# A change to a kernel

A Trainium2 kernel in Tile for eight cores. Each change is traced through the code before it is run; then its result is given, and at the end why.

## The inputs

From the reference program:

~~~python
D_MODEL = 1024
BATCH = 1
SEQ = 2048
DEPTH = 1
CHUNK = 64
N_META = 16
D_CONV = D_MODEL // 2
N_SB_HEADS = 8
SB_HEAD_DIM = 64
D_SB = N_SB_HEADS * SB_HEAD_DIM
D_MIX = D_CONV + D_SB
CONV_WIDTH = 31
Q_BLOCK = 128
D_IN_PROJ = 3 * D_CONV + 4 * D_SB
RMS_EPS = 1e-6
LN_EPS = 1e-5
kernel_name = "hymba_conformer_stickbreaking_trunk"
_drawn_inputs = setup_float32
def setup_float32(seed: int = 0) -> dict:
    key = jax.random.key(0)
    ks = jax.random.split(key, 12)
    f32 = jnp.float32
    nrm = lambda k, shape, s: jax.random.normal(k, shape, f32) * s
    return {
        "x": nrm(ks[0], (BATCH, SEQ, D_MODEL), 1.0),
        "meta_tokens": nrm(ks[1], (N_META, D_MODEL), 1.0),
        "pre_norm_g": 1.0 + nrm(ks[2], (DEPTH, D_MODEL), 0.02),
        "post_norm_g": 1.0 + nrm(ks[3], (DEPTH, D_MODEL), 0.02),
        "w_in": nrm(ks[4], (DEPTH, D_MODEL, D_IN_PROJ), D_MODEL ** -0.5),
        "conv_w": nrm(ks[5], (DEPTH, CONV_WIDTH, D_CONV), CONV_WIDTH ** -0.5),
        "conv_b": nrm(ks[6], (DEPTH, D_CONV), 0.02),
        "conv_ln_g": 1.0 + nrm(ks[7], (DEPTH, D_CONV), 0.02),
        "conv_ln_b": nrm(ks[8], (DEPTH, D_CONV), 0.02),
        "w_pw2": nrm(ks[9], (DEPTH, D_CONV, D_CONV), D_CONV ** -0.5),
        "b_pw2": nrm(ks[10], (DEPTH, D_CONV), 0.02),
        "w_out": nrm(ks[11], (DEPTH, D_MIX, D_MODEL), D_MIX ** -0.5),
    }
def setup_float32(seed=0):
    import zlib
    import numpy as np
    out = dict(_drawn_inputs(seed))
    spreads = {}
    factors = {'post_norm_g': 4.248,
     'conv_b': 3.023,
     'conv_ln_g': 4.783,
     'conv_ln_b': 5.923,
     'b_pw2': 3.341}
    for name, (base, spread) in spreads.items():
        noise = np.random.default_rng([zlib.crc32(name.encode()), seed]).standard_normal(out[name].shape)
        drawn = base * np.exp(spread * noise) if base else spread * noise
        out[name] = __import__('jax').numpy.asarray(drawn.astype(out[name].dtype))
    for name, factor in factors.items():
        out[name] = (out[name] * factor).astype(out[name].dtype)
    return out
def setup_inputs():
    return {k: jnp.asarray(v).astype(jnp.bfloat16) for k, v in setup_float32(0).items()}
~~~

## The kernel

This version passes the check below.

~~~python
import ml_dtypes
import numpy as np
import concourse.bass as bass
from concourse import mybir
DT = mybir.dt
ALU = mybir.AluOpType
AF = mybir.ActivationFunctionType
BF = DT.bfloat16
F32 = DT.float32
GROUPS = [list(range(8))]
NB = 16
A_BLKS = 8
B1 = 4
B2 = 3
KPAD = 128
def input_shard_spec():
    return {}
def _bf(a):
    return np.asarray(a, dtype=np.float32).astype(ml_dtypes.bfloat16)
def _consts():
    ident = np.eye(128, dtype=np.float32)
    q = np.arange(128)[:, None]
    k = np.arange(128)[None, :]
    neg = np.where(k < q, 0.0, -30000.0).astype(np.float32)
    m32 = (np.arange(128)[:, None] % 32 == np.arange(32)[None, :]).astype(np.float32)
    ones = np.full((128, 128), 1.0 / 512.0, np.float32)
    cst = np.concatenate([ident, neg, m32, ones], axis=1)
    sel = np.zeros((8, 76, 76), np.float32)
    for r in range(8):
        sel[r] = np.eye(76)
        if r == 0:
            sel[r, 0:30, 0:30] = 0
            for j in range(16):
                sel[r, 60 + j, 14 + j] = 1.0
    return _bf(cst), _bf(sel.reshape(8 * 76, 76))
def kernel(tc, ins, outs):
    nc = tc.nc
    out = outs[0]
    out2 = out[0]
    x = ins["x"][0]
    w_in = ins["w_in"][0]
    cst_np, sel_np = _consts()
    cst_d = nc.inline_tensor(cst_np, name="cst_tab")
    sel_d = nc.inline_tensor(sel_np, name="sel_tab")
    pid = nc.sync.partition_id()
    pidv = nc.vector.partition_id()
    pida = nc.scalar.partition_id()
    from contextlib import ExitStack
    es = ExitStack()
    P1 = es.enter_context(tc.tile_pool(name="const", bufs=1))
    W3 = es.enter_context(tc.tile_pool(name="work", bufs=3))
    W2 = es.enter_context(tc.tile_pool(name="work2", bufs=2))
    PZ = es.enter_context(tc.tile_pool(name="pz", bufs=2, space=bass.MemoryType.PSUM))
    PT = es.enter_context(tc.tile_pool(name="pt", bufs=2, space=bass.MemoryType.PSUM))
    PM = es.enter_context(tc.tile_pool(name="pm", bufs=3, space=bass.MemoryType.PSUM))
    PO = es.enter_context(tc.tile_pool(name="po", bufs=1, space=bass.MemoryType.PSUM))
    ET = mybir.EngineType
    es.enter_context(tc.manual_schedule(engines={ET.PE, ET.Activation, ET.DVE}))
    es.enter_context(nc.allow_non_contiguous_dma(reason="small strided loads"))
    def t1(shape, dt, name, tag=None):
        return P1.tile(shape, dt, name=name, tag=tag or name)
    def after(d, first):
        tc.add_manual_dep(d.ins, first.ins.name, mybir.DependencyInfo(mybir.DependencyClass.Sync, mybir.DependencyReason.DATA), reason="dma order")
    umT = t1([128, 8, 128], BF, "umT")
    nc.gpsimd.memset(umT[:], 0.0)
    warm = t1([1, 8], F32, "warm")
    nc.vector.memset(warm[:], 0.0)
    nc.scalar.activation(out=warm[:], in_=warm[:], func=AF.Sigmoid)
    xo = t1([128, 2, 1024], BF, "xo")
    hm = t1([76, 1024], BF, "hm", "T3")
    xv = x.rearrange("(b r p) d -> p r b d", b=2, r=8, p=128)
    nc.sync.dma_start(out=xo[:, 0, :], in_=xv[:, bass.ds(pid, 1), 0, :].rearrange("p r d -> p (r d)"))
    nc.sync.dma_start(out=xo[:, 1, :], in_=xv[:, bass.ds(pid, 1), 1, :].rearrange("p r d -> p (r d)"))
    nc.sync.dma_start(out=hm[0:30, :], in_=x[bass.ds((pid * 128 + 2018) % 2048, 30), :])
    nc.sync.dma_start(out=hm[30:60, :], in_=x[bass.ds(pid * 128 + 994, 30), :])
    cst = t1([128, 416], BF, "cst")
    nc.scalar.dma_start(out=cst[:], in_=cst_d[:, :])
    ident = cst[:, 0:128]
    negm = cst[:, 128:256]
    m32 = cst[:, 256:288]
    ones = cst[:, 288:416]
    vrow = t1([24, 128], BF, "vrow")
    nc.scalar.dma_start(out=vrow[0:8, :], in_=ins["pre_norm_g"][0].rearrange("(a p) -> a p", p=128))
    nc.gpsimd.dma_start(out=hm[60:76, :], in_=ins["meta_tokens"][:, :])
    for j, nm in enumerate(("conv_b", "conv_ln_g", "conv_ln_b", "b_pw2")):
        nc.gpsimd.dma_start(out=vrow[8 + 4 * j:12 + 4 * j, :], in_=ins[nm][0].rearrange("(a p) -> a p", p=128))
    wnat = t1([31, 512], BF, "wnat")
    nc.gpsimd.dma_start(out=wnat[:], in_=ins["conv_w"][0])
    wglu = t1([128, 8, 1536], BF, "wglu", "G")
    wv_ = w_in.rearrange("(k p) n -> p k n", p=128)
    wqkvg = t1([128, 8, 256], BF, "wqkvg")
    for j in range(4):
        q, i = (nc.sync, pid) if j < 2 else (nc.scalar, pida)
        q.dma_start(out=wqkvg[:, :, 64 * j:64 * j + 64], in_=wv_[:, :, bass.ds(i * 64 + 1536 + 512 * j, 64)])
    sel = t1([76, 76], BF, "sel")
    nc.sync.dma_start(out=sel[:], in_=sel_d[bass.ds(pid * 76, 76), :])
    nc.sync.dma_start(out=wglu[:, :, 512:768], in_=wv_[:, :, 512:768])
    wpw2 = t1([128, 4, 512], BF, "wpw2")
    pgb = t1([128, 1024], BF, "pgb")
    pgb2 = t1([128, 512], BF, "pgb2")
    xrB = t1([128, 2, 512], BF, "xrB")
    xrC = t1([128, 1024], BF, "xrC")
    def late_loads(first):
        after(nc.sync.dma_start(out=wpw2[:], in_=ins["w_pw2"][0].rearrange("(k p) n -> p k n", p=128)), first)
        after(nc.sync.dma_start(out=pgb[:], in_=ins["post_norm_g"][0:1, :].to_broadcast([128, 1024])), first)
        for h in range(2):
            after(nc.sync.dma_start(out=pgb2[64 * h:64 * h + 64, :], in_=ins["post_norm_g"][0:1, 512 * h:512 * h + 512].to_broadcast([64, 512])), first)
        for b in range(NB - A_BLKS):
            for h in range(2):
                p, c = 64 * h + 16 * (b % 4), b // 4
                after(nc.sync.dma_start(out=xrB[p:p + 16, c, :], in_=x[bass.ds(pid * 16 + 128 * (A_BLKS + b), 16), 512 * h:512 * h + 512]), first)
        after(nc.sync.dma_start(out=xrC[:], in_=x[128 * 15:2048, :]), first)
    vec = t1([128, 24], F32, "vec")
    g8 = t1([128, 8], F32, "g8")
    convb, lng, lnb, bpw = (vec[:, 8 + 4 * j:12 + 4 * j] for j in range(4))
    vps = PM.tile([128, 8], BF, name="vps", tag="m")
    nc.tensor.transpose(vps[:, :], vrow[0:8, :], ident[0:8, 0:8])
    nc.scalar.activation(out=g8[:], in_=vps[:], func=AF.Copy, scale=32.0)
    mhalf = t1([128, 4], F32, "mhalf")
    nc.gpsimd.memset(mhalf[:], -0.5)
    ss = t1([128, 5], F32, "ss")
    rs = t1([128, 3], F32, "rs")
    un = t1([128, 2, 1024], BF, "un", "T1")
    junkh = t1([128, 1024], BF, "junkh", "T5")
    def rstd(c, m, s2=None):
        a2 = 1024e-6 if s2 is None else ss[0:m, s2:s2 + 1]
        nc.vector.tensor_scalar(out=rs[0:m, c:c + 1], in0=ss[0:m, c:c + 1], scalar1=a2, scalar2=None if s2 is None else 1024e-6, op0=ALU.add, **({} if s2 is None else {"op1": ALU.add}))
        return nc.gpsimd.tensor_tensor(out=rs[0:m, c:c + 1], in0=rs[0:m, c:c + 1], in1=mhalf[0:m, 0:1], op=ALU.pow)
    uh = t1([76, 1024], BF, "uh", "T4")
    for b in range(2):
        nc.scalar.activation(out=un[:, b, 0:512], in_=xo[:, b, 0:512], func=AF.Square, accum_out=ss[:, b:b + 1])
        nc.vector.scalar_tensor_tensor(out=un[:, b, 512:1024], in0=xo[:, b, 512:1024], scalar=1.0, in1=xo[:, b, 512:1024], op0=ALU.mult, op1=ALU.mult, accum_out=ss[:, 3 + b:4 + b])
        rstd(b, 128, 3 + b)
    nc.scalar.activation(out=junkh[0:76, :], in_=hm[:], func=AF.Square, accum_out=ss[0:76, 2:3])
    nc.vector.tensor_scalar(out=un[:, 0, :], in0=xo[:, 0, :], scalar1=rs[:, 0:1], scalar2=None, op0=ALU.mult)
    nc.vector.tensor_scalar(out=un[:, 1, :], in0=xo[:, 1, :], scalar1=rs[:, 1:2], scalar2=None, op0=ALU.mult)
    rs_done = rstd(2, 76)
    def late_pool(inst):
        after(inst, rs_done)
    uT = t1([128, 2, 8, 128], BF, "uT")
    uall = [t1([128, 8, 1024], BF, f"uall{b}") for b in range(2)]
    uT_done, uT_act = {}, {}
    def norm_t(b):
        pt = PT.tile([128, 8, 128], BF, name="pt", tag="pt")
        pt2 = PM.tile([128, 8, 128], BF, name="pt2", tag="m")
        for k in range(8):
            nc.tensor.transpose((pt if k < 5 else pt2)[:, k, :], un[:, b, 128 * k:128 * k + 128], ident)
        uT_done[b] = nc.vector.tensor_tensor(out=uT[:, b, 0:5, :], in0=pt[:, 0:5, :], in1=g8[:, 0:5].unsqueeze(2).to_broadcast([128, 5, 128]), op=ALU.mult)
        for k in range(5, 8):
            uT_act[b] = nc.scalar.activation(out=uT[:, b, k, :], in_=pt2[:, k, :], func=AF.Copy, scale=g8[:, k:k + 1])
    def gather_u(b):
        with tc.collective(replica_groups=GROUPS, shared_outs=[uall[b][:]], sems=1, stream=f"u{b}") as cc:
            inc = cc.remote_dma_broadcast_einops(uall[b][:], uT[:, b, :, :].rearrange("p k t -> p (k t)"), remote_sem=cc.sems[0], repeat="R p f -> S p R f")
            cc.wait_inc(cc.sems[0], inc, acquire=[uall[b][:]])
    def load_glu(lo, hi, *firsts):
        d = nc.sync.dma_start(out=wglu[:, :, lo:hi], in_=wv_[:, :, lo:hi])
        for f in firsts:
            after(d, f)
        return d
    norm_t(0)
    gather_u(0)
    nc.vector.tensor_scalar(out=uh[:], in0=hm[:], scalar1=rs[0:76, 2:3], scalar2=None, op0=ALU.mult)
    norm_t(1)
    load_b = load_glu(768, 1024, uT_done[0], uT_act[0])
    load_glu(0, 512, uT_done[0], uT_act[0])
    mark = nc.gpsimd.memset(uall[1][0:1, 0, 0:8], 0.0)
    after(mark, load_b)
    gather_u(1)
    uav = [uall[b][:].rearrange("p r (k t) -> p r k t", k=8) for b in range(2)]
    def pe_warm(n):
        wm = PZ.tile([128, 512], F32, name="wm", tag="z")
        for _ in range(n):
            nc.tensor.matmul(wm[:, 0:256], ident, cst[:, 0:256], start=True, stop=True)
    pe_warm(6)
    ph = PM.tile([128, 8, 60], F32, name="ph", tag="m")
    pm = PM.tile([128, 8, 16], F32, name="pm", tag="m")
    for k in range(8):
        nc.tensor.matmul(ph[:, k, :], uh[:, 128 * k:128 * k + 128], sel[:, 0:60], start=True, stop=True)
        nc.tensor.matmul(pm[:, k, :], uh[:, 128 * k:128 * k + 128], sel[:, 60:76], start=True, stop=True)
    uhT = t1([128, 8, 60], BF, "uhT")
    nc.vector.tensor_tensor(out=uhT[:], in0=ph[:], in1=g8[:].unsqueeze(2).to_broadcast([128, 8, 60]), op=ALU.mult)
    nc.vector.tensor_tensor(out=umT[:, :, 112:128], in0=pm[:], in1=g8[:].unsqueeze(2).to_broadcast([128, 8, 16]), op=ALU.mult)
    xs = t1([128, 4, 2, 160], BF, "xs")
    late_pool(nc.gpsimd.memset(xs[:, :, :, 158:160], 0.0))
    sgb = t1([128, 4, 2, 158], BF, "sgb")
    X = t1([128, 4, 1280], BF, "X", "X")
    def glu_mm(half, cb):
        pg = PM.tile([128, 2, 158], F32, name="pg", tag="m")
        ws = [wglu[:, k, half + 128 * cb: half + 128 * cb + 128] for k in range(8)]
        for k in range(8):
            nc.tensor.matmul(pg[:, :, 30:158], ws[k], uT[:, :, k, :], start=(k == 0), stop=False, skip_group_check=True)
            if k == 4:
                yield pg
        for k in range(8):
            nc.tensor.matmul(pg[:, :, 0:30], ws[k], uhT[:, k, :].rearrange("p (s t) -> p s t", s=2), start=False, stop=(k == 7), skip_group_check=True)
    def glu_b():
        for cb in range(4):
            for pg in glu_mm(512, cb):
                pass
            nc.scalar.activation(out=sgb[:, cb, :, :], in_=pg[:], func=AF.Sigmoid)
            yield
    def glu_a():
        pg = None
        for cb in range(5):
            if cb:
                last = nc.vector.tensor_tensor(out=xs[:, cb - 1, :, 0:158], in0=pg[:], in1=sgb[:, cb - 1, :, :], op=ALU.mult)
            if cb < 4:
                for pg in glu_mm(0, cb):
                    yield
                yield
        xf = xs[:].rearrange("p c s t -> p (c s t)")
        for r in range(4):
            for g in range(4):
                q = nc.gpsimd if g == 0 or (g == 1 and r < 2) else nc.sync
                q.dma_start(out=X[32 * r:32 * r + 32, g, 0:1276], in_=xf[32 * g:32 * g + 32, r:r + 1276])
        late_loads(last)
        yield
    GB = glu_b()
    next(GB)
    wrep = t1([31, 16, 4, 32], BF, "wrep", "T2")
    late_pool(nc.gpsimd.tensor_copy(wrep[:], wnat[:].rearrange("p (g c) -> p g c", c=32).unsqueeze(2).to_broadcast([31, 16, 4, 32])))
    wps = PM.tile([128, 16, 32], F32, name="wps", tag="m")
    for g in range(16):
        nc.tensor.matmul(wps[:, g, :], wrep[:, g, :, :].rearrange("p f c -> p (f c)"), ident[0:31, 0:32], start=True, stop=True)
    wsel = t1([128, 16, 8], BF, "wsel")
    for r in range(4):
        nc.vector.tensor_copy(wsel[32 * r:32 * r + 32, :, :], wps[32 * r:32 * r + 32, :, :].rearrange("p g (d f) -> p g d f", f=4)[:, :, :, r])
    WD = t1([128, 128, 32], BF, "WD", "WD")
    for c in range(4):
        nc.gpsimd.tensor_tensor(out=WD[:, 32 * c:32 * c + 32, :], in0=wsel[:].rearrange("p g d -> p (g d)")[:, 32 * c:32 * c + 32].unsqueeze(2).to_broadcast([128, 32, 32]),
                                in1=m32.unsqueeze(1).to_broadcast([128, 32, 32]), op=ALU.mult)
    vps2 = PM.tile([128, 24], BF, name="vps2", tag="m")
    nc.tensor.transpose(vps2[:, :], vrow[:], ident[0:24, 0:24])
    nc.scalar.copy(vec[:, 8:24], vps2[:, 8:24])
    qk = t1([128, 2048], BF, "qk")
    kT = t1([128, KPAD + 2048], BF, "kT")
    after(nc.gpsimd.memset(kT[64:128, :], 0.0), uT_done[1])
    vv = t1([128, 17, 64], BF, "vv")
    gs = t1([128, 16, 64], BF, "gs")
    next(GB)
    pkm = PM.tile([128, 16], F32, name="pkm", tag="m")
    for k in range(8):
        nc.tensor.matmul(pkm[0:64, :], wqkvg[:, k, 64:128], umT[:, k, 112:128], start=(k == 0), stop=(k == 7))
    nc.vector.tensor_copy(kT[0:64, 112:128], pkm[0:64, :])
    pvm = PM.tile([128, 64], F32, name="pvm", tag="m")
    for k in range(8):
        nc.tensor.matmul(pvm[:], umT[:, k, :], wqkvg[:, k, 128:192], start=(k == 0), stop=(k == 7))
    nc.vector.tensor_copy(vv[:, 0, :], pvm[:])
    proj_done = {}
    def proj(j):
        b, r0 = j // 2, 4 * (j % 2)
        pq = PM.tile([128, 512], F32, name="pq", tag="m")
        for k in range(8):
            nc.tensor.matmul(pq[:], wqkvg[:, k, 0:128], uav[b][:, r0:r0 + 4, k, :], start=(k == 0), stop=(k == 7))
            if k % 2 == 1:
                yield
        nc.scalar.copy(kT[0:64, KPAD + 512 * j:KPAD + 512 * j + 512], pq[64:128, :])
        proj_done[j] = nc.scalar.copy(qk[:, 512 * j:512 * j + 512], pq[:])
        pv = PM.tile([128, 4, 128], F32, name="pv", tag="m")
        for i in range(4):
            for k in range(8):
                nc.tensor.matmul(pv[:, i, :], uav[b][:, r0 + i, k, :], wqkvg[:, k, 128:256], start=(k == 0), stop=(k == 7))
            yield
        nc.scalar.copy(vv[:, 1 + 4 * j:5 + 4 * j, :], pv[:, :, 0:64])
        sg = W2.tile([128, 4, 64], F32, name="sg")
        nc.scalar.activation(out=sg[:], in_=pv[:, :, 64:128], func=AF.Sigmoid)
        nc.vector.tensor_tensor(out=gs[:, 4 * j:4 * j + 4, :], in0=pv[:, :, 64:128], in1=sg[:], op=ALU.mult)
        yield
    NA = 3
    abufs = []
    for i in range(NA):
        ab = t1([128, KPAD + 2048], BF, f"ab{i}")
        late_pool(nc.gpsimd.memset(ab[:, 0:112], 0.0))
        abufs.append(ab)
    PB = [t1([128, 2072], F32, f"PB{i}") for i in range(2)]
    for pb_ in PB:
        late_pool(nc.gpsimd.memset(pb_[:, 2064:2065], 1.0))
    sA = t1([64, 8, 128], BF, "sA")
    sB1 = t1([64, 8, B1 * 16], BF, "sB1")
    sB2 = t1([64, 8, 64], BF, "sB2")
    late_pool(nc.gpsimd.memset(sB2[:], 0.0))
    fold = t1([128, 2, 64], F32, "fold")
    for h in range(2):
        late_pool(nc.gpsimd.tensor_tensor(out=fold[:, h, :], in0=ident[:, 0:64], in1=ident[:, 64:128], op=ALU.add))
    sC = t1([16, 4, 128], BF, "sC")
    rA = t1([128, 4, 128], BF, "rA")
    rB1 = t1([128, 4, B1 * 16], BF, "rB1")
    rB2 = t1([128, 4, 64], BF, "rB2")
    rC = t1([128, 4, 128], BF, "rC")
    def chunks(i):
        n = i + 1
        res = []
        while n > 0:
            if n > 4:
                c = 4
            elif n == 4:
                c = 2
            else:
                c = n
            res.append(c)
            n -= c
        return res
    class Chunk:
        pass
    seq = []
    for i in range(NB):
        hi = KPAD + 128 * (i + 1)
        cl = chunks(i)
        done = 0
        for ci, n in enumerate(cl):
            c = Chunk()
            c.i, c.first, c.last, c.hi = i, ci == 0, ci == len(cl) - 1, hi
            c.lo_b = hi - 128 * n
            c.lo = c.lo_b - 16 if c.last else c.lo_b
            c.w = c.hi - c.lo
            c.base = KPAD + 128 * (i + 1) - 2064
            c.b0 = c.lo_b // 128 - (1 if c.last else 0)
            c.nb = n + (1 if c.last else 0)
            c.j0, done = done, done + c.nb
            seq.append(c)
            hi = c.lo_b
    ob = PO.tile([128, 512], F32, name="ob")
    oblk = [ob[:, 64 * i:64 * i + 64] for i in range(2)]
    def st_z(c):
        z = PZ.tile([128, 512], F32, name="z", tag="z")
        nc.tensor.matmul(z[:, 0:c.w], qk[:, 128 * c.i:128 * c.i + 128], kT[:, c.lo:c.hi], start=True, stop=not c.first, skip_group_check=True)
        if c.first:
            nc.tensor.matmul(z[:, c.w - 128:c.w], ident, negm, start=False, stop=True, skip_group_check=True)
        c.s = W3.tile([128, 512], F32, name="s")
        nc.scalar.activation(out=c.s[:, 0:c.w], in_=z[:, 0:c.w], func=AF.Sigmoid, scale=-0.125)
    def st_scan(c):
        ab, Pb = abufs[c.i % NA], PB[c.i % 2]
        a0, a1 = c.lo - c.base, c.hi - c.base
        s = c.s
        nc.vector.tensor_tensor_scan(out=Pb[:, a0:a1][:, ::-1], data0=s[:, 0:c.w][:, ::-1], data1=s[:, 0:c.w][:, ::-1],
                                     initial=(1.0 if c.first else Pb[:, a1:a1 + 1]), op0=ALU.mult, op1=ALU.bypass)
        (nc.vector if c is seq[-1] else nc.gpsimd).tensor_tensor(out=ab[:, c.lo:c.hi], in0=Pb[:, a0 + 1:a1 + 1], in1=Pb[:, a0:a1], op=ALU.subtract)
    sb_done = {}
    def st_T(c, dn):
        ab = abufs[c.i % NA] if c else None
        pt = PT.tile([128, 8, 128], BF, name="pt", tag="pt")
        if c:
            for j in range(c.nb):
                nc.tensor.transpose(pt[:, j, :], ab[:, 128 * (c.b0 + j):128 * (c.b0 + j) + 128], ident)
        if dn:
            i = dn.i
            if i < 15:
                ps = pt[0:64, 7, :]
                pe_last = nc.tensor.transpose(ps, dn.so[:], ident)
            else:
                ps = pt[0:16, 4:8, :]
                for q in range(4):
                    pe_last = nc.tensor.transpose(ps[:, q, :], dn.so[:, 16 * q:16 * q + 16], ident)
        if c:
            c.aT = W3.tile([128, 5, 128], BF, name="aT")
            ev = nc.scalar.copy(c.aT[:, 0:c.nb, :], pt[:, 0:c.nb, :])
            if dn:
                after(ev, pe_last)
        if dn:
            if i < A_BLKS:
                nc.scalar.copy(sA[:, i, :], ps)
            elif i < 15:
                b, sB = (i - A_BLKS, sB1) if i < A_BLKS + B1 else (i - A_BLKS - B1, sB2)
                sb_done[i] = nc.scalar.copy(sB[:, :, 16 * b:16 * b + 16], ps.rearrange("d (s t) -> d s t", t=16))
            else:
                nc.scalar.copy(sC[:], ps)
    so_done = {}
    def st_av(c):
        o = oblk[c.i % 2]
        for j in range(c.nb):
            mm = nc.tensor.matmul(o, c.aT[:, j, :], vv[:, c.b0 + j, :], start=(c.j0 + j == 0), stop=(c.last and j == c.nb - 1), skip_group_check=True)
            if c.j0 + j == 0 and c.i:
                after(mm, so_done[c.i - 1])
    def st_so(c):
        i = c.i
        c.so = W2.tile([128, 64], BF, name="so")
        so_done[i] = nc.vector.tensor_tensor(out=c.so[:], in0=oblk[i % 2], in1=gs[:, i, :], op=ALU.mult)
    sent = {}
    def exch(dst, src, stream, rearrange=None, repeat=None, sizes=None, first=None):
        with tc.collective(replica_groups=GROUPS, shared_outs=[dst], sems=1, stream=stream) as cc:
            (recv,) = cc.sems
            inc = cc.remote_dma_broadcast_einops(dst, src, remote_sem=recv, rearrange=rearrange, repeat=repeat, sizes=sizes)
            sent[stream] = cc.last_trigger
            if first is not None:
                tc.add_manual_dep(cc.last_trigger.ins, first.ins.name, mybir.DependencyInfo(mybir.DependencyClass.NoSync, mybir.DependencyReason.DATA), reason="send order")
            cc.wait_inc(recv, inc, acquire=[dst])
    cT = t1([128, 2, 4, 128], BF, "cT")
    call = t1([128, 8, 512], BF, "call", "WD")
    def conv_path():
        yy = t1([128, 4, 2, 256], BF, "yy", "T1")
        pc = None
        for cb in range(5):
            if cb:
                nc.scalar.activation(out=yy[:, cb - 1, 0, :], in_=pc[:].rearrange("p s t -> p (s t)"), func=AF.Identity, bias=convb[:, cb - 1:cb])
                nc.scalar.activation(out=yy[:, cb - 1, 1, :], in_=pc[:].rearrange("p s t -> p (s t)"), func=AF.Square, bias=convb[:, cb - 1:cb])
            if cb == 4:
                break
            pc = PM.tile([128, 2, 128], F32, name="pc", tag="m")
            for d in range(8):
                for g in range(4):
                    nc.tensor.matmul(pc[32 * g:32 * g + 32, :, :], WD[:, (cb * 4 + g) * 8 + d, :],
                                     X[:, g, 320 * cb:320 * cb + 320].rearrange("p (s t) -> p s t", s=2)[:, :, 4 * d:4 * d + 128], start=(d == 0), stop=(d == 7),
                                     tile_position=(0, 32 * g), skip_group_check=True)
                if d % 4 == 3:
                    yield
        yield
        pst = PM.tile([128, 2, 256], F32, name="pst", tag="m")
        for cb in range(4):
            nc.tensor.matmul(pst[:].rearrange("p a t -> p (a t)"), ones, yy[:, cb, :, :].rearrange("p a t -> p (a t)"), start=(cb == 0), stop=(cb == 3))
        yield
        mu2 = t1([128, 2, 256], F32, "mu2")
        mub = t1([128, 256], BF, "mub")
        nc.scalar.activation(out=mu2[:, 0, :], in_=pst[:, 0, :], func=AF.Square)
        mu_done = nc.scalar.copy(mub[:], pst[:, 0, :])
        after(nc.vector.tensor_tensor(out=mu2[:, 1, :], in0=pst[:, 1, :], in1=mu2[:, 0, :], op=ALU.subtract), mu_done)
        yield
        vd = t1([128, 2], F32, "vd")
        vj = t1([128, 128], BF, "vj")
        for sg_ in range(2):
            nc.vector.scalar_tensor_tensor(out=vj[:], in0=mu2[:, 1, 128 * sg_:128 * sg_ + 128], scalar=0.0, in1=ident, op0=ALU.max, op1=ALU.mult, accum_out=vd[:, sg_:sg_ + 1])
        vr = t1([128, 2], F32, "vr")
        nc.vector.tensor_scalar(out=vr[:], in0=vd[:], scalar1=1e-5, scalar2=None, op0=ALU.add)
        nc.gpsimd.tensor_tensor(out=vr[:], in0=vr[:], in1=mhalf[:, 0:2], op=ALU.pow)
        yn = t1([128, 4, 256], BF, "yn", "T2")
        yn2 = t1([128, 4, 256], BF, "yn2", "T3")
        sl = t1([128, 4, 256], BF, "sl", "T4")
        lin = t1([128, 4, 256], BF, "lin", "T5")
        cs = t1([128, 4, 256], BF, "cs")
        dd = t1([128, 2, 128], BF, "dd")
        rb = t1([128, 256], BF, "rb")
        nc.vector.tensor_tensor(out=yn[:], in0=yy[:, :, 0, :], in1=mub[:].unsqueeze(1).to_broadcast([128, 4, 256]), op=ALU.subtract)
        yield
        for sg_ in range(2):
            nc.vector.tensor_scalar(out=dd[:, sg_, :], in0=ident, scalar1=vr[:, sg_:sg_ + 1], scalar2=512.0, op0=ALU.mult, op1=ALU.mult)
        yield
        prl = PM.tile([128, 256], F32, name="prl", tag="m")
        nc.tensor.matmul(prl[:], ones, dd[:].rearrange("p s t -> p (s t)"), start=True, stop=True)
        nc.scalar.copy(rb[:], prl[:])
        yield
        nc.vector.tensor_tensor(out=yn2[:], in0=yn[:], in1=rb[:].unsqueeze(1).to_broadcast([128, 4, 256]), op=ALU.mult)
        yield
        for h in range(3):
            if h:
                nc.vector.tensor_tensor(out=cs[:, 2 * h - 2:2 * h, :], in0=lin[:, 2 * h - 2:2 * h, :], in1=sl[:, 2 * h - 2:2 * h, :], op=ALU.mult)
            if h < 2:
                for cb in (2 * h, 2 * h + 1):
                    nc.scalar.activation(out=sl[:, cb, :], in_=yn2[:, cb, :], func=AF.Sigmoid, scale=lng[:, cb:cb + 1], bias=lnb[:, cb:cb + 1])
                    nc.vector.tensor_scalar(out=lin[:, cb, :], in0=yn2[:, cb, :], scalar1=lng[:, cb:cb + 1], scalar2=lnb[:, cb:cb + 1], op0=ALU.mult, op1=ALU.add)
            yield
        pp = None
        for co in range(5):
            if co:
                nc.vector.scalar_tensor_tensor(out=cT[:, :, co - 1, :], in0=pp[:], scalar=bpw[:, co - 1:co], in1=gate[:, co - 1, :, :], op0=ALU.add, op1=ALU.mult)
            if co == 4:
                break
            pp = PM.tile([128, 2, 128], F32, name="pp", tag="m")
            for k in range(4):
                nc.tensor.matmul(pp[:], wpw2[:, k, 128 * co:128 * co + 128], cs[:, k, :], start=(k == 0), stop=(k == 3))
            yield
        exch(call[:], cT[:, 1, :, :].rearrange("p c t -> p (c t)"), "c", repeat="R p f -> S p R f")
        yield
    gate = t1([128, 4, 2, 128], BF, "gate")
    def gate_path():
        pg = None
        for cb in range(5):
            if cb:
                sg = W2.tile([128, 2, 128], F32, name="sgt")
                nc.scalar.activation(out=sg[:], in_=pg[:], func=AF.Sigmoid)
                nc.vector.tensor_tensor(out=gate[:, cb - 1, :, :], in0=pg[:], in1=sg[:], op=ALU.mult)
            if cb == 4:
                break
            pg = PM.tile([128, 2, 128], F32, name="pgt", tag="m")
            for k in range(8):
                nc.tensor.matmul(pg[:], wglu[:, k, 1024 + 128 * cb:1024 + 128 * cb + 128], uT[:, :, k, :], start=(k == 0), stop=(k == 7))
                if k % 4 == 3:
                    yield
        nc.sync.dma_start(out=woc, in_=ins["w_out"][0, 0:512, :].rearrange("(k p) n -> p k n", p=128))
        wosv = ins["w_out"][0, 512:1024, :].rearrange("(h q l) n -> h l q n", h=8, q=4, l=16)
        for h in range(8):
            nc.sync.dma_start(out=wos[16 * h:16 * h + 16, :, :], in_=wosv[h])
        yield
    def outproj(cl, rs_, xres, y, res, tail):
        pz = [PM.tile([128, 512], F32, name="po", tag="m") for _ in range(2)]
        for k in range(4):
            for h in range(2):
                nc.tensor.matmul(pz[h][:], cl(k), woc[:, k, 512 * h:512 * h + 512], start=(k == 0), stop=False)
                if tail or h:
                    yield
        sq = W2.tile([128, 2], F32, name="sq")
        tt = W2.tile([128, 1024], BF, name="tt")
        r = W2.tile([128, 1], F32, name="rr")
        def square(h):
            return nc.scalar.activation(out=tt[:, 512 * h:512 * h + 512], in_=pz[h][:], func=AF.Square, scale=1.0 / 32, accum_out=sq[:, h:h + 1])
        def scaled(h):
            return nc.vector.tensor_tensor(out=tg[:, 512 * h:512 * h + 512], in0=pz[h][:], in1=pgb[:, 512 * h:512 * h + 512], op=ALU.mult)
        if tail:
            tg = t1([128, 1024], BF, "tg", "T1")
        for h in range(2):
            for k in range(4):
                nc.tensor.matmul(pz[h][:], rs_[:, k, :], wos[:, k, 512 * h:512 * h + 512], start=False, stop=(k == 3))
                if k % 2 and not tail:
                    yield
            done = square(h)
            if tail and h == 0:
                after(scaled(0), done)
        yield
        nc.vector.tensor_scalar(out=r[:], in0=sq[:, 0:1], scalar1=sq[:, 1:2], scalar2=1e-6, op0=ALU.add, op1=ALU.add)
        nc.gpsimd.tensor_tensor(out=r[:], in0=r[:], in1=mhalf[:, 0:1], op=ALU.pow)
        yield
        if tail:
            scaled(1)
            nc.scalar.activation(out=tt[:, 512:1024], in_=tg[:, 512:1024], func=AF.Copy, scale=r[:, 0:1])
            nc.vector.scalar_tensor_tensor(out=tt[:, 0:512], in0=tg[:, 0:512], scalar=r[:, 0:1], in1=xres[:, 0:512], op0=ALU.mult, op1=ALU.add)
            res(tt, 0)
            nc.vector.tensor_tensor(out=tt[:, 512:1024], in0=tt[:, 512:1024], in1=xres[:, 512:1024], op=ALU.add)
            res(tt, 1)
        else:
            for h in range(2):
                nc.scalar.activation(out=tt[:, 512 * h:512 * h + 512], in_=pz[h][:], func=AF.Copy, scale=r[:, 0:1])
            yield
            nc.vector.tensor_tensor(out=tt[:, 0:512], in0=tt[:, 0:512], in1=pgb[:, 0:512], op=ALU.mult)
            for h in range(2):
                c = slice(512 * h, 512 * h + 512)
                if h:
                    yield
                    nc.vector.tensor_tensor(out=tt[:, c], in0=tt[:, c], in1=pgb[:, c], op=ALU.mult)
                nc.vector.tensor_tensor(out=y[:, c], in0=tt[:, c], in1=xres[:, c], op=ALU.add)
        yield
    def outproj_b(cl, rs_, xres, y, tail):
        pz = PM.tile([128, 512], F32, name="po", tag="m")
        for k in range(4):
            for h in range(2):
                nc.tensor.matmul(pz[64 * h:64 * h + 64, :], cl(k), woc[:, k, 512 * h:512 * h + 512], start=(k == 0), stop=False, tile_position=(0, 64 * h), skip_group_check=True)
            if k % 2 == 1:
                yield
        for k in range(4):
            for h in range(2):
                nc.tensor.matmul(pz[64 * h:64 * h + 64, :], rs_[:, k, :], wos[:, k, 512 * h:512 * h + 512], start=False, stop=(k == 3), tile_position=(0, 64 * h), skip_group_check=True)
            if k % 2 == 1:
                yield
        sq = W2.tile([128, 2], F32, name="sq")
        tt = W2.tile([128, 512], BF, name="tt")
        r = W2.tile([128, 1], F32, name="rr")
        nc.scalar.activation(out=tt[:], in_=pz[:], func=AF.Square, scale=1.0 / 32, accum_out=sq[:, 0:1])
        yield
        pf = (PZ if tail else PM).tile([128, 512], F32, name="pf", tag="z" if tail else "m")[:, 0:1]
        nc.tensor.matmul(pf, fold[:].rearrange("p h t -> p (h t)"), sq[:, 0:1], start=True, stop=True)
        nc.vector.tensor_scalar(out=r[:], in0=pf, scalar1=1e-6, scalar2=None, op0=ALU.add)
        nc.gpsimd.tensor_tensor(out=r[:], in0=r[:], in1=mhalf[:, 0:1], op=ALU.pow)
        yield
        if tail:
            nc.vector.tensor_tensor(out=tt[:], in0=pz[:], in1=pgb2[:], op=ALU.mult)
            nc.vector.scalar_tensor_tensor(out=y[:], in0=tt[:], scalar=r[:, 0:1], in1=xres, op0=ALU.mult, op1=ALU.add)
        else:
            nc.scalar.activation(out=tt[:], in_=pz[:], func=AF.Copy, scale=r[:, 0:1])
            yield
            nc.vector.tensor_tensor(out=tt[:], in0=tt[:], in1=pgb2[:], op=ALU.mult)
            nc.vector.tensor_tensor(out=y[:], in0=tt[:], in1=xres, op=ALU.add)
        yield
    yA = t1([128, 1024], BF, "yA")
    yB1 = t1([128, 512], BF, "yB1", "T3")
    yB2 = t1([128, 512], BF, "yB2", "T5")
    yAall_ = t1([128, 8, 1024], BF, "yAall_", "uall0")
    yBall_ = t1([128, B1 + B2, 1024], BF, "yBall_", "uall1")
    yAall = yAall_[:]
    yB1all, yB2all = yBall_[:, 0:B1, :], yBall_[:, B1:B1 + B2, :]
    cB = t1([128, 4, 8, 16], BF, "cB")
    callv = call[:].rearrange("p r (c t) -> p r c t", c=4)
    wo = t1([128, 8, 1024], BF, "wo", "G")
    woc, wos = wo[:, 0:4, :], wo[:, 4:8, :]
    def drain(g):
        for _ in g:
            pass
    def copy_c():
        nc.vector.tensor_copy(cB[:], callv[:, :, :, bass.ds(pidv * 16, 16)].rearrange("p b c t -> p c b t"))
        yield
    def send_a():
        exch(rA[:], sA[:].rearrange("d s t -> d (s t)"), "s", rearrange="R (q l) (S f) -> S (R l) q f", sizes={"q": 4, "l": 16})
        yield
    def send_b(r, sb):
        exch(r[:], sb[:].rearrange("d s t -> d (s t)"), "s", rearrange="R (q l) (S f) -> S (R l) q f", sizes={"q": 4, "l": 16})
        yield
    def send_c():
        exch(rC[:].rearrange("p q t -> p (q t)"), sC[:].rearrange("l q t -> l (q t)"), "s", repeat="R l f -> S (R l) f")
        yield
    def halves(t):
        return [t[:, :, 512 * h:512 * h + 512] for h in range(2)]
    def send_y(name, yall, parts, rows, repeat, sizes=None, joint=False, behind=None):
        rows = rows.rearrange("(b p) d -> p b d", p=128)
        if joint:
            with tc.collective(replica_groups=GROUPS, shared_outs=[yall], sems=1, stream=f"{name}0") as cc:
                inc = sum(cc.remote_dma_broadcast_einops(d, s_, remote_sem=cc.sems[0], repeat=repeat, sizes=sizes) for d, s_ in zip(halves(yall), parts))
                cc.wait_inc(cc.sems[0], inc, acquire=[yall])
            yield
            for h in range(2):
                st = nc.sync.dma_start(out=halves(rows)[h], in_=halves(yall)[h])
                if h:
                    after(st, sb_done[A_BLKS + B1 + B2 - 1])
            yield
            return
        for h in range(2):
            exch(halves(yall)[h], parts[h], f"{name}{h}", repeat=repeat, sizes=sizes, first=sent.get(behind))
            if h == 0:
                yield
        for h in range(2):
            nc.sync.dma_start(out=halves(rows)[h], in_=halves(yall)[h])
        yield
    def send_yb(yall, y, b0, n, **kw):
        return send_y(f"yb{b0}_", yall, [y[64 * h:64 * h + 16 * n, :] for h in range(2)], out2[128 * b0:128 * (b0 + n), :], "R (b t) f -> S (R t) b f", {"b": n, "t": 16}, **kw)
    def store_c(y, h):
        nc.scalar.dma_start(out=out2[1920:2048, 512 * h:512 * h + 512], in_=y[:, 512 * h:512 * h + 512])
    P = [proj(j) for j in range(4)]
    GA, GT, CV = glu_a(), gate_path(), conv_path()
    OA = outproj(lambda k: cT[:, 0, k, :], rA[:], xo[:, 0, :], yA, None, False)
    OB1 = outproj_b(lambda k: cB[:, k, 0:4, :].rearrange("p b t -> p (b t)"), rB1[:], xrB[:, 0, :], yB1, False)
    OB2 = outproj_b(lambda k: cB[:, k, 4:8, :].rearrange("p b t -> p (b t)"), rB2[:], xrB[:, 1, :], yB2, True)
    OC = outproj(lambda k: callv[:, 7, k, :], rC[:], xrC[:], None, store_c, True)
    CC, SA, SB1, SB2, SC, SYA = copy_c(), send_a(), send_b(rB1, sB1), send_b(rB2, sB2), send_c(), send_y("ya", yAall, [yA[:, 512 * h:512 * h + 512] for h in range(2)], out2[0:1024, :], "R p f -> S p R f", behind="s")
    SYB1, SYB2 = send_yb(yB1all, yB1, A_BLKS, B1, joint=True), send_yb(yB2all, yB2, A_BLKS + B1, B2, behind="s")
    plan = {}
    def at(g, *ticks):
        for t in ticks:
            plan.setdefault(t, []).append(g)
    early = {}
    def pre(g, *ticks):
        for t in ticks:
            early.setdefault(t, []).append(g)
    at(GB, 0, 0, 0)
    at(GA, 0, 0, 0, 0, 1, 1, 1, 1, 2)
    at(P[1], 1, 2, 2, 2, 3, 3, 3, 4, 4)
    at(P[2], 4, 4, 5, 5, 5, 6, 6, 6, 7)
    at(CV, 7, 7, 7, 8, 8, 8, 9, 9, 9)
    at(CV, *range(10, 19))
    at(GT, 10, 11, 11, 12, 12, 13, 13, 14, 14)
    at(P[3], 15, 15, 16, 16, 17, 17, 18, 18, 19)
    at(SA, 18)
    at(CV, 19, 20, 21, 22, 23)
    at(OA, 22, 23, 24, 24, 25, 25, 26, 26, 27)
    pre(OA, 28, 30, 31, 32)
    at(CC, 27)
    at(SB1, 31)
    at(SYA, 31, 32)
    at(OB1, 29, 30, 34, 35, 35)
    pre(OB1, 37, 38, 39)
    at(SYB1, 39, 43)
    at(OB2, 38, 39)
    at(SB2, 43)
    at(OC, 43, 43, 44)
    at(OB2, 46, 47, 47)
    at(SC, 48)
    at(OB2, 48)
    at(OC, 48, 48, 48, 48, 48)
    at(OB2, 49)
    at(SYB2, 50, 50)
    at(OC, 51, 52, 53, 54)
    LAG = 3
    pe_warm(8)
    drain(P[0])
    load_glu(1024, 1536, proj_done[0])
    nch = len(seq)
    for t in range(nch + LAG + 3):
        cur, told, vold, dn = (seq[t - d] if 0 <= t - d < nch else None for d in (0, LAG, LAG + 1, LAG + 2))
        dn = dn if dn and dn.last else None
        if cur:
            st_z(cur)
        if vold and t <= nch:
            st_av(vold)
        if told or dn:
            st_T(told, dn)
        if vold and t > nch:
            st_av(vold)
        if vold and vold.last:
            st_so(vold)
        for g in early.pop(t, ()):
            next(g, None)
        if cur:
            st_scan(cur)
        for g in plan.pop(t, ()):
            next(g, None)
    for t in sorted({*plan, *early}):
        for g in early.get(t, []) + plan.get(t, []):
            next(g, None)
    for g in [*P, GB, GA, GT, CV, CC, OA, OB1, OB2, OC, SA, SB1, SB2, SC, SYA, SYB1, SYB2]:
        assert next(g, None) is None
    es.close()
~~~

## The check

Each version is built for the chip and then run in the instruction-level simulator with its race detector on. The run must end, and the outputs must be finite and agree with the reference within bounds. A version can fail by a data race, a semaphore race, a deadlock, NaN or inf, wrong values, a read of memory that it has not written, or a refusal by the build. The simulator fills memory that was never written with NaN and refuses most reads of bytes that still belong to an earlier tile. Tile gives a tile its slot at its first write; tiles of one tag take their slots in the order in which the code first writes them, while other ready work may be reordered; a deadlock over slots is found when the kernel is built. The race detector takes semaphore waits and drains, with what follows from them, as order. Queue order serves between TensorE's matmuls and transposes, except in the row-tile case below; on another engine it does not order a compute instruction's write after an earlier compute instruction's read, whatever the distance. It also counts as data races, when nothing orders them, two engines on one PSUM bank and 32-partition quadrant, reads included; two matmuls from different row tiles of one tiling mode into one bank and quadrant; and two Pool instructions in which different Q7 cores both read or both write the same 16 partitions, the cores being counted from each operand's start partition. A wait on an engine's compute instruction covers its earlier compute instructions. Most reads of SBUF or PSUM bytes last written under another tensor's name are refused, padding included.

## Change 1, to the kernel above

~~~diff
--- before.py
+++ after.py
@@ -282,7 +282,8 @@
     fold = t1([128, 2, 64], F32, "fold")
     for h in range(2):
         late_pool(nc.gpsimd.tensor_tensor(out=fold[:, h, :], in0=ident[:, 0:64], in1=ident[:, 64:128], op=ALU.add))
-    sC = t1([16, 4, 128], BF, "sC")
+    sC = t1([64, 128], BF, "sC")
+    gsT = t1([64, 3, 128], BF, "gsT")
     rA = t1([128, 4, 128], BF, "rA")
     rB1 = t1([128, 4, B1 * 16], BF, "rB1")
     rB2 = t1([128, 4, 64], BF, "rB2")
@@ -321,6 +322,8 @@
             hi = c.lo_b
     ob = PO.tile([128, 512], F32, name="ob")
     oblk = [ob[:, 64 * i:64 * i + 64] for i in range(2)]
+    TB = {A_BLKS + B1 - 1: 0, A_BLKS + B1 + B2 - 1: 1, NB - 1: 2}
+    oT = {i: ob[0:64, 128 + 128 * n:256 + 128 * n] for i, n in TB.items()}
     def st_z(c):
         z = PZ.tile([128, 512], F32, name="z", tag="z")
         nc.tensor.matmul(z[:, 0:c.w], qk[:, 128 * c.i:128 * c.i + 128], kT[:, c.lo:c.hi], start=True, stop=not c.first, skip_group_check=True)
@@ -335,7 +338,6 @@
         nc.vector.tensor_tensor_scan(out=Pb[:, a0:a1][:, ::-1], data0=s[:, 0:c.w][:, ::-1], data1=s[:, 0:c.w][:, ::-1],
                                      initial=(1.0 if c.first else Pb[:, a1:a1 + 1]), op0=ALU.mult, op1=ALU.bypass)
         (nc.vector if c is seq[-1] else nc.gpsimd).tensor_tensor(out=ab[:, c.lo:c.hi], in0=Pb[:, a0 + 1:a1 + 1], in1=Pb[:, a0:a1], op=ALU.subtract)
-    sb_done = {}
     def st_T(c, dn):
         ab = abufs[c.i % NA] if c else None
         pt = PT.tile([128, 8, 128], BF, name="pt", tag="pt")
@@ -344,13 +346,8 @@
                 nc.tensor.transpose(pt[:, j, :], ab[:, 128 * (c.b0 + j):128 * (c.b0 + j) + 128], ident)
         if dn:
             i = dn.i
-            if i < 15:
-                ps = pt[0:64, 7, :]
-                pe_last = nc.tensor.transpose(ps, dn.so[:], ident)
-            else:
-                ps = pt[0:16, 4:8, :]
-                for q in range(4):
-                    pe_last = nc.tensor.transpose(ps[:, q, :], dn.so[:, 16 * q:16 * q + 16], ident)
+            ps = pt[0:64, 7, :]
+            pe_last = nc.tensor.transpose(ps, dn.so[:], ident)
         if c:
             c.aT = W3.tile([128, 5, 128], BF, name="aT")
             ev = nc.scalar.copy(c.aT[:, 0:c.nb, :], pt[:, 0:c.nb, :])
@@ -359,20 +356,34 @@
         if dn:
             if i < A_BLKS:
                 nc.scalar.copy(sA[:, i, :], ps)
-            elif i < 15:
+            else:
                 b, sB = (i - A_BLKS, sB1) if i < A_BLKS + B1 else (i - A_BLKS - B1, sB2)
-                sb_done[i] = nc.scalar.copy(sB[:, :, 16 * b:16 * b + 16], ps.rearrange("d (s t) -> d s t", t=16))
-            else:
-                nc.scalar.copy(sC[:], ps)
-    so_done = {}
+                nc.scalar.copy(sB[:, :, 16 * b:16 * b + 16], ps.rearrange("d (s t) -> d s t", t=16))
+    so_done, sb_done = {}, {}
+    def gate_T(*blks):
+        pg = PM.tile([128, 3, 128], BF, name="pgT", tag="m")
+        for i in blks:
+            nc.tensor.transpose(pg[0:64, TB[i], :], gs[:, i, :], ident)
+        yield
+        nc.scalar.copy(gsT[:], pg[0:64, :, :])
+        yield
     def st_av(c):
         o = oblk[c.i % 2]
         for j in range(c.nb):
-            mm = nc.tensor.matmul(o, c.aT[:, j, :], vv[:, c.b0 + j, :], start=(c.j0 + j == 0), stop=(c.last and j == c.nb - 1), skip_group_check=True)
+            if c.i in TB:
+                mm = nc.tensor.matmul(oT[c.i], vv[:, c.b0 + j, :], c.aT[:, j, :], start=(c.j0 + j == 0), stop=(c.last and j == c.nb - 1), skip_group_check=True)
+            else:
+                mm = nc.tensor.matmul(o, c.aT[:, j, :], vv[:, c.b0 + j, :], start=(c.j0 + j == 0), stop=(c.last and j == c.nb - 1), skip_group_check=True)
             if c.j0 + j == 0 and c.i:
                 after(mm, so_done[c.i - 1])
     def st_so(c):
         i = c.i
+        if i in TB:
+            b, dst = (i - A_BLKS, sB1) if i < A_BLKS + B1 else (i - A_BLKS - B1, sB2)
+            dst = sC[:] if i == NB - 1 else dst[:, :, 16 * b:16 * b + 16]
+            split = (lambda a: a) if i == NB - 1 else (lambda a: a.rearrange("d (s t) -> d s t", t=16))
+            so_done[i] = sb_done[i] = nc.vector.tensor_tensor(out=dst, in0=split(oT[i]), in1=split(gsT[:, TB[i], :]), op=ALU.mult)
+            return
         c.so = W2.tile([128, 64], BF, name="so")
         so_done[i] = nc.vector.tensor_tensor(out=c.so[:], in0=oblk[i % 2], in1=gs[:, i, :], op=ALU.mult)
     sent = {}
@@ -581,7 +592,7 @@
         exch(r[:], sb[:].rearrange("d s t -> d (s t)"), "s", rearrange="R (q l) (S f) -> S (R l) q f", sizes={"q": 4, "l": 16})
         yield
     def send_c():
-        exch(rC[:].rearrange("p q t -> p (q t)"), sC[:].rearrange("l q t -> l (q t)"), "s", repeat="R l f -> S (R l) f")
+        exch(rC[:], sC[:], "s", repeat="R (q l) t -> S (R l) q t", sizes={"q": 4, "l": 16})
         yield
     def halves(t):
         return [t[:, :, 512 * h:512 * h + 512] for h in range(2)]
@@ -615,6 +626,7 @@
     OB1 = outproj_b(lambda k: cB[:, k, 0:4, :].rearrange("p b t -> p (b t)"), rB1[:], xrB[:, 0, :], yB1, False)
     OB2 = outproj_b(lambda k: cB[:, k, 4:8, :].rearrange("p b t -> p (b t)"), rB2[:], xrB[:, 1, :], yB2, True)
     OC = outproj(lambda k: callv[:, 7, k, :], rC[:], xrC[:], None, store_c, True)
+    GG = gate_T(*TB)
     CC, SA, SB1, SB2, SC, SYA = copy_c(), send_a(), send_b(rB1, sB1), send_b(rB2, sB2), send_c(), send_y("ya", yAall, [yA[:, 512 * h:512 * h + 512] for h in range(2)], out2[0:1024, :], "R p f -> S p R f", behind="s")
     SYB1, SYB2 = send_yb(yB1all, yB1, A_BLKS, B1, joint=True), send_yb(yB2all, yB2, A_BLKS + B1, B2, behind="s")
     plan = {}
@@ -638,16 +650,17 @@
     at(OA, 22, 23, 24, 24, 25, 25, 26, 26, 27)
     pre(OA, 28, 30, 31, 32)
     at(CC, 27)
-    at(SB1, 31)
+    at(GG, 20, 21)
+    at(SB1, 30)
     at(SYA, 31, 32)
     at(OB1, 29, 30, 34, 35, 35)
     pre(OB1, 37, 38, 39)
     at(SYB1, 39, 43)
     at(OB2, 38, 39)
-    at(SB2, 43)
+    at(SB2, 42)
     at(OC, 43, 43, 44)
     at(OB2, 46, 47, 47)
-    at(SC, 48)
+    at(SC, 47)
     at(OB2, 48)
     at(OC, 48, 48, 48, 48, 48)
     at(OB2, 49)
@@ -660,7 +673,7 @@
     nch = len(seq)
     for t in range(nch + LAG + 3):
         cur, told, vold, dn = (seq[t - d] if 0 <= t - d < nch else None for d in (0, LAG, LAG + 1, LAG + 2))
-        dn = dn if dn and dn.last else None
+        dn = dn if dn and dn.last and dn.i not in TB else None
         if cur:
             st_z(cur)
         if vold and t <= nch:
@@ -680,6 +693,6 @@
     for t in sorted({*plan, *early}):
         for g in early.get(t, []) + plan.get(t, []):
             next(g, None)
-    for g in [*P, GB, GA, GT, CV, CC, OA, OB1, OB2, OC, SA, SB1, SB2, SC, SYA, SYB1, SYB2]:
+    for g in [*P, GG, GB, GA, GT, CV, CC, OA, OB1, OB2, OC, SA, SB1, SB2, SC, SYA, SYB1, SYB2]:
         assert next(g, None) is None
     es.close()
~~~

### Trace

1. The hunks in order.
 - `sC` goes from [16,4,128] to [64,128]; `gsT` [64,3,128] bf16 is new.
 - `TB` = {11:0, 14:1, 15:2}; `oT` names columns 128:256, 256:384 and 384:512 of `ob`, partitions 0:64.
 - `st_T` loses the block-15 form and the copy into `sC`; `sb_done` moves.
 - `gate_T` is new: a PM tile of tag "m", three transposes, one ScalarE copy into `gsT`.
 - `st_av` swaps its operands for TB blocks; `st_so` writes `sB1`, `sB2` or `sC` directly from VectorE.
 - `send_c` changes its pattern.
 - `GG` runs at ticks 20 and 21; SB1 moves 31→30, SB2 43→42, SC 48→47; `dn` is dropped for TB blocks.

2. SBUF space. The old `sC` took 4·128·2 = 1024 B per partition. The new `sC` takes 256 B and `gsT` 768 B, also 1024 B. There is no growth.

3. Tick numbers. Chunk counts for blocks 0..15 are 1,1,1,2,2,2,2,3,3,3,3,4,4,4,4,5, so `nch` = 44. Last chunk indices are 10→22, 11→26, 12→30, 13→34, 14→38, 15→43. `st_so` runs at index+4: block 11 at t=30, 14 at t=42, 15 at t=47. The transposes of ordinary blocks run at index+5: block 10 at 27, 12 at 35, 13 at 39.

 Do the earlier sends precede a producer? The plan runs at the end of each tick, after `st_so`. SB1 at 30 follows block 11's product and block 10's copy at 27. SB2 at 42 follows block 14's product and block 13's copy at 39. SC at 47 follows block 15's product. Every write is traced before its send, so the dependencies on both ScalarE and VectorE are recorded.

4. The transposed product. `nc.tensor.matmul(oT[c.i], vv[:, c.b0 + j, :], c.aT[:, j, :], ...)` has a stationary operand [128 keys, 64] and a moving operand [128 keys, 128 queries]. By the Trainium skill's TensorE page the result is `lhsT.T @ rhs`, here [64,128]: head dimension by query. That is the transpose of the former result and fits `oT`. Output starts at partition 0, K is 128, N is 128, and both operands are bf16. The operands are legal.

5. `has_written` bits in the `ob` bank. All of `ob` is 512 fp32 columns, exactly one bank, so each `start=True` clears bits for the others. The Trainium skill's PSUM page says such a matmul clears the whole bank on the quadrants it writes. Does a group still open lose its bits? Blocks run one after another.
 - Block 10's last `st_av` is at t=26, and block 11 begins with chunk 23 at t=27.
 - Block 11 holds flags start, none, ..., stop through t=30, and block 12 starts at t=31.
 - Block 11 clears only quadrants 0 and 1; block 12 writes 128 partitions and clears all four.
 - Blocks 14 to 15: chunk 38 at t=42, chunk 39 at t=43.

 Only one group is ever open, and data of finished groups is not cleared.

6. Bank conflicts on `ob`. VectorE reads `oT[11]` while block 12 could write columns 0:64 of the same bank. The line `after(mm, so_done[c.i - 1])` holds block 12's first matmul on `so_done[11]`, which the TB branch sets: `so_done[i] = sb_done[i] = nc.vector.tensor_tensor(...)`. Later matmuls follow that one on TensorE in order. Block 11's first matmul likewise waits on `so_done[10]`. The product reads what the group's last matmul wrote, a plain tracked read after write, and earlier matmuls finish first. No pair is left open.

7. `gate_T`: are all gates written? `P[3]` has 4+4+1 = 9 yields and nine ticks ending at 19. The line writing `gs[:, 12:16, :]` runs before its ninth yield, at tick 19. Blocks 11, 14 and 15 are therefore written before tick 20. Each transpose takes [128,64] bf16 to `pg[0:64, n, :]`, bf16 to bf16. The row of 3·128·2 = 768 B lies in one bank. These bf16 transposes never accumulate, so three in a bank do no harm. The copy reads `pg[0:64, :, :]`, all three slots written. `gsT` is full at tick 21, nine ticks before its first read at 30.

8. Slots of tag "m" (three). Conv path nexts: nine by tick 9, nine over 10..18, then ticks 19..23 are steps 19..23, where 19..22 are the `pp` loop. At tick 20 the conv step reads pp0 and opens pp1; then `GG` opens its tile. At tick 21 the conv step reads pp1 and opens pp2, then `GG` copies its tile out. At tick 22 pp2 is read, pp3 opens, then OA opens two `po` tiles. The peak is pp3 plus two `po`, three in all; pp1, `pgT` and pp2 all have their last readers emitted earlier or in that same step before the `po` writes. Could TensorE stand waiting on a reader behind it in program order? The VectorE read of pp2 depends on tick 21 matmuls only, so no cycle forms. The generator has emitted all its work after two nexts, and the final assert gets None.

9. The product's operands. `split(oT[i])` is [64,8,16] in PSUM, `split(gsT[:, TB[i], :])` is [64,8,16] in SBUF, and the output is `sB1[:, :, 48:64]` for block 11 (b=3) and `sB2[:, :, 32:48]` for block 14 (b=2). Only one tensor input lies in PSUM, as the skill requires, and all start at partition 0. For block 15, `dst` is replaced by `sC[:]` and `split` is the identity: [64,128] throughout. `sB2` columns 48:64 still come from the memset; its overlap with the VectorE write is a tracked order.

10. The removed path. `dn.so` is not made for TB blocks, and `dn.i not in TB` keeps `st_T` from reading it. At t=48 neither `told` nor `dn` exists, so no tile is opened. For the remaining blocks `ps = pt[0:64, 7, :]`, and `after(ev, pe_last)` still separates ScalarE's read from TensorE's write in that bank; `c` exists at all those ticks, the last being 39.
 `sb_done` is read only in `send_y`, for index 14. SYB1's second step is at 43, and `sb_done[14]` is set at 42. No key is missing.

11. `send_c`. Source [64,128] with `(q l) t`, q=4, l=16, to `rC` [128,4,128] as `(R l) q t`. Thus `rC[16R+l, q, t]` = `sC[16q+l, t]`. `wos` loads partition 16h+l, slot q, from row 512+64h+16q+l through `h q l`, so the contraction matches.
 Does the partition split into a later dim mis-address? The Trainium skill's DMA page warns of raw patterns stepping partitions there. The helper's lowering is left out; the code does use `"R (b t) f -> S (R t) b f"` with b=4, t=16 for SYB1, the same split of a 64-row source. The returned `inc` is what `wait_inc` takes, so a different descriptor count needs no constant. This closes as far as printed lines allow.

12. Waits moved earlier. If GpSimd waits for SB1 at 30, does another core's send need later GpSimd work? The send needs block 11's product, whose last subtract is at t=26. SB2's last subtract is at t=38; block 15's final subtract is on VectorE at t=43. At tick 47 OB2's `pow` is traced before SC, by registration order. `sent["s"]` is SB1's trigger when SYA runs at 31. Each trigger precedes its own wait on every core, so no cycle appears.

13. Weighing. The riskiest new access is the VectorE read of `oT` in the bank that the next block writes and clears; `after(mm, so_done[c.i - 1])` closes it with the new `so_done` entry. Next is the split in `send_c`, matched by SYB1's pattern. Gates, slots and send ticks all close by count. The forecast is a pass.

Verdict before the run: it passes the check (chance of passing: 86 in 100).

### Result

The version passed the check.

## Why change 1 passed

A near version deadlocked:

~~~text
concourse.bass_interp.DeadlockException: Deadlock detected!
Tile pgT_1384 (needed by I-1385, InstMatmult from kernel.py::366) is waiting for a slot of tag 'm' of pool 'pm' (bufs=3); all of that tag's slots are held by po_1379, po_1380, pp_1374.
If the tiles on a line above must be live at the same time, raise bufs= for their tag or give some of them another tag.
Core 0, ins I-1387, InstMatmult from kernel.py::329 deadlocked waiting for instruction I-1385, InstMatmult from kernel.py::366 to start in instruction I-1387
Core 0, ins I-1388, InstMatmult from kernel.py::331 deadlocked waiting for instruction I-1387, InstMatmult from kernel.py::329 to start in instruction I-1388
[cut]
~~~

From that version to this one:

~~~diff
--- before.py
+++ after.py
@@ -362,9 +362,10 @@
     so_done, sb_done = {}, {}
     def gate_T(*blks):
+        pg = PM.tile([128, 3, 128], BF, name="pgT", tag="m")
         for i in blks:
-            pg = PM.tile([128, 128], BF, name="pgT", tag="m")
-            nc.tensor.transpose(pg[0:64, :], gs[:, i, :], ident)
-            yield
-            nc.scalar.copy(gsT[:, TB[i], :], pg[0:64, :])
+            nc.tensor.transpose(pg[0:64, TB[i], :], gs[:, i, :], ident)
+        yield
+        nc.scalar.copy(gsT[:], pg[0:64, :, :])
+        yield
     def st_av(c):
         o = oblk[c.i % 2]
@@ -650,5 +651,5 @@
     pre(OA, 28, 30, 31, 32)
     at(CC, 27)
-    at(GG, 20, 21, 22, 23)
+    at(GG, 20, 21)
     at(SB1, 30)
     at(SYA, 31, 32)
~~~

The easiest place to break is tag `m` of the pool made with `tc.tile_pool(name="pm", bufs=3, ...)`. At tick 22 the conv step reads the third `pp` tile and opens the fourth, then `OA` opens two `po` tiles. That is three tiles for three slots.

The near version opened one `pgT` per block at ticks 20, 21 and 22. Its third came after those three, because `GG` is registered after `CV` and `OA`. The message names exactly this: `pgT_1384` waits while `po_1379`, `po_1380` and `pp_1374` hold the slots.

The read that would free `pp` is traced at tick 23, behind that tick's scan on VectorE. The scan needs the score matmul of tick 23, and the message shows I-1387 waiting for I-1385, the `pgT` transpose. That closes the cycle; the VectorE half is read from the code, since the log is cut.

In this version `pg = PM.tile([128, 3, 128], BF, name="pgT", tag="m")` stands before the loop, and `at(GG, 20, 21)` copies it out at tick 21, before the `po` tiles open. The deciding rule, from the code and the message, is that TensorE, where `manual_schedule` fixes its order, must not wait for a slot whose release depends on work traced behind it on TensorE.

On a chip. No chip run of this version is shown, and a pass in the simulator leaves that open.

The trace in hindsight. The forecast was right. Step 8 decided it: its slot count, pp3 plus two `po`, is the near version's holder list.

Step 8 is false in "depends on tick 21 matmuls only": that read also takes `gate` and follows tick 22's scan on VectorE. Tick 22's score matmul precedes the `po` matmuls, so no cycle forms.

Step 12 is false in "At tick 47 OB2's `pow` is traced before SC": the two nexts at 47 are OB2's fourth and fifth, ending at the Square; `pow` is in the sixth, at 48, after SC. Its GpSimd wait does not exist by default: `cc.wait_inc` holds no engine.

Step 11 rested on the helper's left-out lowering; the pass settles that for the simulator only.

To carry over. When a helper that opens tiles of a shared PSUM tag is added to a fixed per-tick plan, list the live tiles at each tick in plan order, and check that every release needed by a new tile can run without work traced behind that tile on the waiting engine.
